# A change to a kernel

A Trainium2 kernel in raw Bass. Each change is traced through the code before it is run; then its result is given, and at the end why.

## The inputs

From the reference program:

~~~python
D_MODEL = 1024
BATCH = 1
SEQ = 1024
DEPTH = 1
DEC_BATCH = 8
DEC_SEQ = 8
PAST_LEN = 2048
PAGE_SIZE = 128
N_HEADS = 8
HEAD_DIM = 64
N_KV_HEADS = 2
GROUP = N_HEADS // N_KV_HEADS
ATTN_WIDTH = N_HEADS * HEAD_DIM
KV_WIDTH = N_KV_HEADS * HEAD_DIM
WINDOW = 128
BLOCK = WINDOW
POOL_WIDTH = D_MODEL // 2
POOL_WINDOWS = (2, 4, 8, 16)
N_POOL_GROUPS = len(POOL_WINDOWS)
POOL_GROUP_WIDTH = POOL_WIDTH // N_POOL_GROUPS
POOL_STATE = max(POOL_WINDOWS) - 1
D_FF = 4 * D_MODEL
N_BUCKETS = 32
MAX_DISTANCE = 128
RMS_EPS = 1e-6
NEG_INF = -1e30
IN_WIDTH = ATTN_WIDTH + 2 * KV_WIDTH + POOL_WIDTH + 2 * D_MODEL
SPLITS = (ATTN_WIDTH, ATTN_WIDTH + KV_WIDTH, ATTN_WIDTH + 2 * KV_WIDTH,
          ATTN_WIDTH + 2 * KV_WIDTH + POOL_WIDTH,
          ATTN_WIDTH + 2 * KV_WIDTH + POOL_WIDTH + D_MODEL)
kernel_name = "hybrid_swa_sink_pool_gated_decode_step"
_drawn_inputs = setup_inputs
def setup_inputs(seed: int = 0) -> dict:
    key = jax.random.key(seed)
    ks = jax.random.split(key, 24)
    nrm = lambda k, shape, s: jax.random.normal(k, shape, jnp.float32) * s
    n_pages = PAST_LEN // PAGE_SIZE
    del n_pages
    return {
        "x_prompt": nrm(ks[0], (BATCH, SEQ, D_MODEL), 1.0),
        "x_sample": nrm(ks[1], (DEC_BATCH, DEC_SEQ, D_MODEL), 1.0),
        "cache_k_win": nrm(ks[2], (DEPTH, DEC_BATCH, WINDOW, N_KV_HEADS, HEAD_DIM), 1.0),
        "cache_v_win": nrm(ks[3], (DEPTH, DEC_BATCH, WINDOW, N_KV_HEADS, HEAD_DIM), 1.0),
        "state_pool": nrm(ks[4], (DEPTH, DEC_BATCH, POOL_STATE, POOL_WIDTH), 1.0),
        "norm_pre_mix": 1.0 + nrm(ks[5], (DEPTH, D_MODEL), 0.05),
        "norm_post_mix": 1.0 + nrm(ks[6], (DEPTH, D_MODEL), 0.05),
        "norm_pre_mlp": 1.0 + nrm(ks[7], (DEPTH, D_MODEL), 0.05),
        "norm_post_mlp": 1.0 + nrm(ks[8], (DEPTH, D_MODEL), 0.05),
        "w_in": nrm(ks[9], (DEPTH, D_MODEL, IN_WIDTH), D_MODEL ** -0.5),
        "b_in": nrm(ks[10], (DEPTH, IN_WIDTH), 0.02),
        "attn_sinks": nrm(ks[11], (DEPTH, N_HEADS), 0.5),
        "rel_bias_table": nrm(ks[12], (N_BUCKETS, N_HEADS), 0.5),
        "w_attn_up": nrm(ks[13], (DEPTH, ATTN_WIDTH, D_MODEL), ATTN_WIDTH ** -0.5),
        "w_pool_grp": nrm(ks[14], (DEPTH, N_POOL_GROUPS, POOL_GROUP_WIDTH, POOL_GROUP_WIDTH), POOL_GROUP_WIDTH ** -0.5),
        "pool_scale": 1.0 + nrm(ks[15], (DEPTH, POOL_WIDTH), 0.1),
        "w_pool_up": nrm(ks[16], (DEPTH, POOL_WIDTH, D_MODEL), POOL_WIDTH ** -0.5),
        "w_out": nrm(ks[17], (DEPTH, D_MODEL, D_MODEL), D_MODEL ** -0.5),
        "w_mlp_up": nrm(ks[18], (DEPTH, D_MODEL, D_FF), D_MODEL ** -0.5),
        "w_mlp_down": nrm(ks[19], (DEPTH, D_FF, D_MODEL), D_FF ** -0.5),
    }
def setup_inputs(seed=0):
    import zlib
    import numpy as np
    out = dict(_drawn_inputs(seed))
    spreads = {}
    factors = {'b_in': 2.69, 'attn_sinks': 8.0}
    for name, (base, spread) in spreads.items():
        noise = np.random.default_rng([zlib.crc32(name.encode()), seed]).standard_normal(out[name].shape)
        drawn = base * np.exp(spread * noise) if base else spread * noise
        out[name] = __import__('jax').numpy.asarray(drawn.astype(out[name].dtype))
    for name, factor in factors.items():
        out[name] = (out[name] * factor).astype(out[name].dtype)
    return out
~~~

## The kernel

This version passes the check below. Parts that the changes do not touch are left out, as marked.

~~~python
import math
from contextlib import ExitStack
import numpy as np
import concourse.bass as bass
from concourse import mybir
D = 1024
SEQ = 1024
NB_DEC, T_DEC = 8, 8
SROWS = NB_DEC * T_DEC
ROWS = SEQ + SROWS
P = 128
KD = D // P
HEADS, HD, KVH = 8, 64, 2
GRP = HEADS // KVH
KVW = KVH * HD
AW = HEADS * HD
WIN = 128
PW = D // 2
PT_ = PW // P
PSTATE = 15
DFF = 4 * D
BUCKETS, MAXD = 32, 128
EPS = 1e-6
NEG = -1e30
IN_W = AW + 2 * KVW + PW + 2 * D
COL_K, COL_V, COL_UP = AW, AW + KVW, AW + 2 * KVW
COL_GA, COL_GP = COL_UP + PW, COL_UP + PW + D
CH = [(0, 384), (384, 384), (768, ROWS - 768)]
NC_ = len(CH)
NBLK = SEQ // P
RT = NBLK + 1
KXW = WIN + T_DEC
FB = 4
NFB = DFF // (FB * P)
FY = 3 * P
SCALE = HD ** -0.5
U_K, U_V, U_Q, U_UP = 0, 1, 2, 6
U_D = 10
U_E = U_D + 3 * KD
U_M = U_E + KD
N_UNITS = U_M + 8 * NFB
G_GATE0 = 3 * U_D
G_GRP = G_GATE0 + 6
G_D = G_GATE0 + 3 * PT_
G_E = G_D + 12 * KD
G_M = G_E + 3 * KD
UP_G, DOWN_G = 3 * FB, 3 * KD
N_GROUPS = G_M + (UP_G + DOWN_G) * NFB
LAST = NFB - 1
def g_in(n, c):
    return 2 * c + n if n < U_Q else 3 * n + c
def g_gate(j, x, c):
    return (G_GATE0 if j == 0 else G_D + 12 * j) + 3 * x + c
def g_mix(j, c, x):
    return G_D + 12 * j + 6 + 2 * c + x
def group_reader(g):
# ... lines 57 to 62 left out
    if g < G_D + 12:
        return "D"
    if g < G_E:
        return "A" if (g - G_D) % 12 < 6 else "D"
    if g < G_M:
        return "A"
    return "A" if (g - G_M) % (UP_G + DOWN_G) < UP_G else "D"
FREED = []
_n = {"A": 0, "D": 0}
for _g in range(N_GROUPS):
    _e = group_reader(_g)
    _n[_e] += 1
    FREED.append((_e, _n[_e]))
def unit_end(n):
    if n < U_D:
        return g_in(n, 2) + 1
    if n < U_E:
        j, x = divmod(n - U_D, 3)
        return g_gate(j, x, 2) + 1 if x < 2 else g_mix(j, 2, 1) + 1
    if n < U_M:
        return G_E + 2 * KD + (n - U_E) + 1
    blk, x = divmod(n - U_M, 8)
    base = G_M + (UP_G + DOWN_G) * blk
    if x < FB:
        return base + (2 * FB + x + 1 if blk == 0 else 3 * x + 3)
    v = x - FB
    return base + UP_G + (2 * KD + 2 * v + 2 if blk == LAST else 6 * v + 6)
def per_block(value_of, blk):
    if isinstance(blk, int):
        return value_of(blk)
    v1, v2 = value_of(1), value_of(2)
    return blk * (v2 - v1) + (2 * v1 - v2)
YCH = [(0, 512), (512, 384), (896, ROWS - 896)]
A_UNITS = 4 * GRP + 1
A_STEPS = A_UNITS + 4
FILL = 3 * (U_D - U_Q - 1)
assert A_STEPS == FILL == 21
POOL_PIECES = [(640, 384), (256, 384), (0, 256)]
def build(nc, I, O):
    f32, f32r = mybir.dt.float32, mybir.dt.float32r
    ALU, ACT = mybir.AluOpType, mybir.ActivationFunctionType
    ctx = ExitStack()
    with ctx:
        T = ROWS * 4
        def at(name, shape, off, dt=f32):
            return nc.alloc_sbuf_tensor_at(name, shape, dt, offset=16512 + off)
# ... lines 109 to 112 left out
        CON = A3 + 8704
        RING = CON + 5472
# ... lines 115 to 159 left out
        wo = at("wo", [P, KD, 2, D], R24, f32r)
# ... lines 161 to 167 left out
        acc = at("acc", [P, KD, ROWS], R24)
# ... lines 169 to 182 left out
        ps = ctx.enter_context(nc.psum_tensor("ps", [P, 8, 512], f32))
        bias_dram = nc.dram_tensor("bias_by_distance", [HEADS, FY], f32).ap()
        def sem(name):
            return ctx.enter_context(nc.semaphore(name))
        raw_in = [sem(f"raw_in{i}") for i in range(2)]
        w_hi, w_lo, done = sem("w_hi"), sem("w_lo"), sem("group_done")
        freed = {"A": sem("freed_by_scalar"), "D": sem("freed_by_vector")}
# ... lines 190 to 205 left out
        f_sq, f_hi, f_lo = sem("f_sq"), sem("f_hi"), sem("f_lo")
        y_t, y_h, y_p, y_ra, y_rd = (sem(n) for n in ("y_t", "y_h", "y_p", "y_ra", "y_rd"))
        y_out, moved_out, rows_out, state_out = (sem(n) for n in ("y_out", "moved_out", "rows_out", "state_out"))
        block = ctx.enter_context(nc.Block())
        def bank_of(g):
            return g % 2 if g < G_GATE0 else g % 4
        def before_in_bank(g):
            q = g - 1
            while q >= 0 and bank_of(q) != bank_of(g):
                q -= 1
            return q
        def slot(n):
            if U_E < n < U_M:
                s, i = wo, n - U_E
            elif U_M <= n < U_M + FB:
                s, i = wo, n - U_M
            elif n >= N_UNITS - 2:
                s, i = xw, n % 2
            else:
                s, i = wr, n % 2
            return s[:, i, 0, :], s[:, i, 1, :]
        def slot_free(n):
            if U_E < n <= U_M:
                return G_E
            if n < U_M + FB and n > U_M:
                return unit_end(U_E + n - U_M)
            if n == U_M + FB:
                return unit_end(U_E)
            if n == U_M + FB + 1:
                return G_E
            if n >= N_UNITS - 2:
                return unit_end(N_UNITS - 5)
            return unit_end(n - 2) if n >= 2 else 0
        def is_block(blk, n):
            return isinstance(blk, int) and blk == n
        def g_up(blk, j, c):
            return G_M + (UP_G + DOWN_G) * blk + (FB * c + j if is_block(blk, 0) else NC_ * j + c)
        def g_down(blk, m, c):
            return G_M + (UP_G + DOWN_G) * blk + UP_G + (KD * c + m if is_block(blk, LAST) else NC_ * m + c)
        def e_up(blk, j, c):
            return UP_G * blk + (FB * c + j if is_block(blk, 0) else NC_ * j + c)
        def ycs(c):
            return slice(YCH[c][0], YCH[c][0] + YCH[c][1])
        def cs(c):
            return slice(CH[c][0], CH[c][0] + CH[c][1])
        MAIN = [(j, c) for j in range(FB) for c in range(NC_)]
        DOWN = [(m, c) for m in range(KD) for c in range(NC_)]
        U_LASTD = U_M + 8 * LAST + FB
        STAGE3 = [(j, c) for c in range(2) for j in range(FB)]
        def y_tiles(c, m):
            a, b = YCH[c][0] // P, (YCH[c][0] + YCH[c][1] + P - 1) // P
            return [r for r in range(a, b) if min(r - a, 2) + 5 == m]
        def bank_up(blk, j, c):
            return bank_of(g_up(blk if isinstance(blk, int) else 1, j, c))
        def bank_down(blk, m, c):
            return bank_of(g_down(blk if isinstance(blk, int) else 1, m, c))
        def vcol(n):
            return {U_K: GRP, U_V: GRP + 1}.get(n, n - U_Q if n < U_UP else n)
        MX, MM, NM, DD, ES, LL, RR = range(7)
        def keys(u, x):
            if u == A_UNITS - 1:
                return 0, KXW
            return (WIN, WIN) if u % 4 == 0 and x % 2 == 0 else (0, 2 * WIN)
        def scores(x):
            return ps[:, 2 + x // 2, (x % 2) * 2 * WIN:(x % 2 + 1) * 2 * WIN]
        def o_place(u, part, half):
            if u < A_UNITS - 1:
                c0 = (2 * (u % 4) + half) * P
                return qo[:, part, u // 4, c0:c0 + P], ps[:, 7, half * P:(half + 1) * P]
            c0 = SEQ + half * 4 * T_DEC
            dst = qo[:, part, :, c0:c0 + 4 * T_DEC].rearrange("p i (b t) -> p i b t", t=T_DEC)
            src = ps[:, 7, half * P:(half + 1) * P].rearrange("p (b i t) -> p i b t", b=4, i=GRP)
            return dst, src
        @block.sync
        def _(sp):
            def unit(n, s):
                sp.dma_start(raw[:, s, :], I["weights"][n]).then_inc(raw_in[s], 16)
            def x_load(r):
                if r < NBLK:
                    sp.dma_start(xrow[:, r, :], I["x_prompt"][0, r * P:(r + 1) * P, :]).then_inc(x_in[r], 16)
                else:
                    sp.dma_start(xrow_s[:, :], I["x_sample"].rearrange("b t n -> (b t) n")).then_inc(x_in[r], 16)
# ... lines 288 to 306 left out
            for r in range(RT):
                sp.wait_ge(y_ra, r + 1)
                sp.wait_ge(y_rd, r + 1)
                if r < NBLK:
# ... lines 311 to 315 left out
        def _(pool):
# ... lines 317 to 319 left out
            pool.affine_select(out=ident[:, :], in_=ident[:, :], compare_op=ALU.not_equal, fill=1.0,
                               base=0, pattern=[[-1, P]], channel_multiplier=1).then_inc(ident_set, 1)
            pool.memset(brow[:, :], NEG).then_inc(consts, 1)
            pool.memset(anti[:, :], 0.0).then_inc(zeroed, 1)
            pool.memset(ones[:, :], 1.0).then_inc(consts, 1)
            pool.wait_ge(zeroed, 2)
            pool.affine_select(out=anti[:, :], in_=anti[:, :], compare_op=ALU.not_equal, fill=1.0,
                               base=1 - P, pattern=[[1, P]], channel_multiplier=1).then_inc(consts, 1)
            pool.dma_start(vcache[:, :, :], I["cache_v_win"][0].rearrange("b s g d -> s b (g d)")).then_inc(late_in, 16)
            pool.dma_start(sink[:, :], I["attn_sinks"].to_broadcast([P, HEADS])).then_inc(src_in, 16)
# ... lines 330 to 363 left out
            def chained(ins):
                steps[0] += 1
                ins.then_inc(pl, 1)
                pool.wait_ge(pl, steps[0])
            def window(src, scratch, w, width, at_col):
                span, cur, n, i = 1, src, width + w - 1, 0
                base = at_col - (w - 1)
                while span < w:
                    n -= span
                    chained(pool.tensor_tensor(scratch[i % 2](0, n), cur(base + span, n), cur(base, n), ALU.add))
                    cur, base, span, i = scratch[i % 2], 0, 2 * span, i + 1
                return cur
            pool.wait_ge(late_in, 16 * 3)
            pool.wait_ge(pads, 1)
            EXT = PSTATE + T_DEC
# ... lines 379 to 406 left out
            def add_product_squares(c, m):
                if m:
                    pool.wait_ge(e_sq, KD * c + m + 1)
                    if m > 1:
                        pool.wait_ge(e_add, 7 * c + m - 1)
                    total, square, w = (ssa, sqa, CH[c][1]) if c < NC_ else (ssy, sqy, YCH[c - NC_][1])
                    pool.tensor_tensor(total[:, 0:w], total[:, 0:w], square[m % 2][:, 0:w], ALU.add).then_inc(e_add, 1)
            def add_h_squares(c, k):
                if k:
                    pool.wait_ge(n_sq, KD * c + k + 1)
                    if k > 1:
                        pool.wait_ge(n_add, 7 * c + k - 1)
                    w = CH[c][1]
                    pool.tensor_tensor(ssb[:, 0:w], ssb[:, 0:w], sqb[k % 2][:, 0:w], ALU.add).then_inc(n_add, 1)
# ... lines 421 to 444 left out
        def _(act):
            def split(n):
                act.wait_ge(raw_in[n % 2], 16 * (n // 2 + 1))
                if slot_free(n):
                    act.wait_ge(done, slot_free(n))
                act.activation(slot(n)[0], raw[:, n % 2, :], ACT.Copy).then_inc(w_hi, 1)
            def x_stats(r):
                n = P if r < NBLK else SROWS
                src = xrow[:, r, :] if r < NBLK else xrow_s[:, :]
                act.wait_ge(x_in[r], 16)
                act.wait_ge(x_sd, r + 1)
                act.activation(xsq[0:n, :], src, ACT.Square, accum_out=ss[0:n, r:r + 1]).then_inc(x_ss, 1)
                act.wait_ge(x_ss, r + 1)
                act.activation(rs[0:n, r:r + 1], ss[0:n, r:r + 1], ACT.Sqrt, bias=eps[0:n], scale=1.0 / D).then_inc(x_sd, 1)
            def x_high(r):
                n = P if r < NBLK else SROWS
                act.wait_ge(x_t, r + 1)
                src = ps[:, 2 + 2 * (r % 2):4 + 2 * (r % 2), :].rearrange("p a (k n) -> p (a k) n", n=P)
                act.activation(xn[:, 0, :, r * P:r * P + n], src[:, :, 0:n], ACT.Copy).then_inc(x_hi, 1)
# ... lines 464 to 557 left out
            def gate(j, x, c):
                g = g_gate(j, x, c)
                act.wait_ge(done, g + 1)
                if j:
                    act.wait_ge(mixed, 3 * (j - 1) + c + 1)
                act.activation((sga, sgp)[x][:, cs(c)], ps[:, bank_of(g), 0:CH[c][1]], ACT.Sigmoid,
                               bias=vec[:, 10 + KD * x + j:11 + KD * x + j]).then_inc(freed["A"], 1)
                if c == 0:
                    split(U_D + 3 * j + x + 1)
# ... lines 567 to 588 left out
            for c in range(NC_):
                act.activation(xn[:, 0, 0:KD - 1, cs(c)], mix[:, 0:KD - 1, cs(c)], ACT.Copy).then_inc(m_hi, 1)
                if c == 0:
                    split(U_E)
            for c in range(NC_):
                act.wait_ge(mixed, 3 * (KD - 1) + c + 1)
                act.activation(xn[:, 0, KD - 1, cs(c)], mix[:, KD - 1, cs(c)], ACT.Copy).then_inc(m_hi, 1)
            split(U_E + 1)
            def product_square(c, m, src):
                total, square, w = (ssa, sqa, CH[c][1]) if c < NC_ else (ssy, sqy, YCH[c - NC_][1])
                if m == 0 and c:
                    act.wait_ge(n_sum, 2 * c - 1 if c <= NC_ else NC_ + c)
                if m >= 3:
                    act.wait_ge(e_add, 7 * c + m - 2)
                dst = total if m == 0 else square[m % 2]
                act.activation(dst[:, 0:w], src, ACT.Square).then_inc(e_sq, 1)
            def root(s, w, dst=rstd):
                act.wait_ge(n_sum, s + 1)
                act.activation(dst[:, 0:w], ps[:, 4, 0:w], ACT.Sqrt, bias=eps, scale=1.0 / D).then_inc(n_sd, 1)
            def norm_part(c, m):
                w = CH[c][1]
                if m == 0:
                    root(2 * c, w)
                elif m <= 4:
                    for k in (2 * m - 2, 2 * m - 1):
                        act.wait_ge(n_h, KD * c + k + 1)
                        if k == 0 and c == 0:
                            act.wait_ge(state_out, 16 * 2)
                        if k == 0 and c:
                            act.wait_ge(n2_lo, KD * c)
                        if k >= 3:
                            act.wait_ge(n_add, 7 * c + k - 2)
                        act.activation((ssb if k == 0 else sqb[k % 2])[:, 0:w], hh[:, k, cs(c)], ACT.Square).then_inc(n_sq, 1)
                elif m == 5:
                    root(2 * c + 1, w)
                else:
                    for k in range(4 * (m - 6), 4 * (m - 5)):
                        act.wait_ge(n2_t, KD * c + k + 1)
                        act.activation(xn[:, 0, k, cs(c)], sqb[k % 2][:, 0:w], ACT.Copy).then_inc(n2_hi, 1)
            def hidden(blk, j, c):
                g, e, w = g_up(blk, j, c), e_up(blk, j, c), CH[c][1]
                f = sqa[(NC_ * j + c if not isinstance(blk, int) else e) % 2][:, 0:w]
                act.wait_ge(done, g + 1)
                if isinstance(blk, int) and e < 2:
                    act.wait_ge(e_add, 7 * NC_)
                else:
                    act.wait_ge(f_lo, e - 1)
                act.activation(f, ps[:, bank_up(blk, j, c), 0:w], ACT.Relu).then_inc(freed["A"], 1)
                act.wait_ge(freed["A"], per_block(lambda b: FREED[g_up(b, j, c)][1], blk))
                act.activation(f, f, ACT.Square).then_inc(f_sq, 1)
                act.wait_ge(f_sq, e + 1)
                act.activation(ff[:, 0, j, cs(c)], f, ACT.Copy).then_inc(f_hi, 1)
            def split_mlp(blk, x):
                n = U_M + x
                act.wait_ge(raw_in[n % 2], per_block(lambda b: 16 * ((U_M + 8 * b + x) // 2 + 1), blk))
                act.wait_ge(done, per_block(lambda b: unit_end(U_M + 8 * b + x - 2), blk))
                act.activation(wr[:, n % 2, 0, :], raw[:, n % 2, :], ACT.Copy).then_inc(w_hi, 1)
            for st in range(NC_ + 1):
                for m in range(KD):
                    if st < NC_:
                        g = G_E + KD * st + m
                        act.wait_ge(done, g + 1)
                        product_square(st, m, ps[:, bank_of(g), 0:CH[st][1]])
                        act.activation(hh[:, m, cs(st)], ps[:, bank_of(g), 0:CH[st][1]], ACT.Copy).then_inc(freed["A"], 1)
                    else:
                        hidden(0, *STAGE3[m])
                    if st == 0 and m < 6:
                        split(U_E + 2 + m)
                    if st == 2 and 2 <= m < 2 + FB:
                        split(U_M + m - 2)
                    if st == 3 and m in (2, 3):
                        split(U_M + FB + m - 2)
                    if st:
                        norm_part(st - 1, m)
            for j in range(FB):
                hidden(0, j, 2)
            for x in (6, 7, 8):
                act.wait_ge(done, g_down(0, 2 * (x - 5), 0) + 1)
                split_mlp(0, x) if x < 8 else split_mlp(1, 0)
            def mlp_block(blk):
                for j, c in MAIN:
                    hidden(blk, j, c)
                    if c == 0:
                        split_mlp(blk, j + 1)
                for x in (5, 6, 7, 8):
                    act.wait_ge(done, per_block(lambda b: G_M + 36 * b + UP_G + 6 * (x - 5) + 1, blk))
                    split_mlp(blk, x) if x < 8 else split_mlp(blk + 1, 0)
            with act.Fori(1, LAST) as blk:
                mlp_block(blk)
            for j, c in MAIN:
                hidden(LAST, j, c)
                if c == 0:
                    split(U_M + 8 * LAST + j + 1)
            def y_part(c, m):
                if m == 0:
                    root(2 * NC_ + c, YCH[c][1], rsy)
                for r in y_tiles(c, m):
                    n = min(P, ROWS - r * P)
                    act.wait_ge(y_p, r + 1)
                    act.activation(yrow[0:n, r, 0:D // 2], ps[0:n, 4 + 2 * (r % 2), :], ACT.Copy).then_inc(y_ra, 1)
            split(U_LASTD + 1)
            for st in range(NC_ + 1):
                for m in range(KD):
                    if st < NC_:
                        g = g_down(LAST, m, st)
                        act.wait_ge(freed["D"], FREED[g][1])
                        product_square(NC_ + st, m, acc[:, m, ycs(st)])
                    if st == 0 and m in (0, 1):
                        split(U_LASTD + 2 + m)
                    if st:
                        y_part(st - 1, m)
        @block.vector
        def _(dve):
            def lo(n):
                dve.wait_ge(w_hi, n + 1)
                hi_, lo_ = slot(n)
                dve.tensor_tensor(lo_, raw[:, n % 2, :], hi_.bitcast(f32), ALU.subtract).then_inc(w_lo, 1)
            steps = [0]
            def chained(ins):
                steps[0] += 1
                ins.then_inc(dvs, 1)
                dve.wait_ge(dvs, steps[0])
            def x_scale(r):
                n = P if r < NBLK else SROWS
                x = xrow[:, r, :] if r < NBLK else xrow_s[:, :]
                dve.wait_ge(x_sd, r + 2)
                dve.reciprocal(rs[0:n, r:r + 1], rs[0:n, r:r + 1]).then_inc(x_rs, 1)
                dve.wait_ge(x_rs, r + 1)
                dve.scalar_tensor_tensor(out=x, in0=x, scalar=rs[0:n, r:r + 1], in1=gbc[0:n, :],
                                         op0=ALU.mult, op1=ALU.mult).then_inc(x_n, 1)
            def x_low(r):
                n = P if r < NBLK else SROWS
                dve.wait_ge(x_hi, r + 1)
                src = ps[:, 2 + 2 * (r % 2):4 + 2 * (r % 2), :].rearrange("p a (k n) -> p (a k) n", n=P)
                dve.tensor_tensor(xn[:, 1, :, r * P:r * P + n], src[:, :, 0:n],
                                  xn[:, 0, :, r * P:r * P + n].bitcast(f32), ALU.subtract).then_inc(x_lo, 1)
            his = [0]
            def in_group(n, c):
# ... lines 727 to 735 left out
                if c == NC_ - 1:
                    new = src[:, w - SROWS:w]
                    if n == U_K:
                        dve.tensor_scalar(kf[:, :], src[:, w - SROWS - WIN:w], b, None, ALU.add).then_inc(kf_r, 1)
                        dve.wait_ge(kc_r, 1)
                        dve.tensor_scalar(kxT[:, :, WIN:], new.rearrange("p (b s) -> p b s", s=T_DEC), b, None, ALU.add)
                    else:
                        dve.tensor_scalar(qs[:, :, n - U_Q, :], new.rearrange("p (b s) -> p b s", s=T_DEC), b, None, ALU.add)
                dve.scalar_tensor_tensor(out=dst[:, 1, cs(c)], in0=src, scalar=b, in1=dst[:, 0, cs(c)].bitcast(f32),
                                         op0=ALU.add, op1=ALU.subtract).then_inc(freed["D"], 1)
            dve.wait_ge(gbc_in, 16)
            x_scale(0)
# ... lines 748 to 850 left out
            def mix_group(j, c):
                w = CH[c][1]
                ga = g_mix(j, c, 0)
                dve.wait_ge(done, ga + 2)
                dve.wait_ge(freed["A"], FREED[g_gate(j, 1, c)][1])
                dve.tensor_tensor(sga[:, cs(c)], ps[:, bank_of(ga), 0:w], sga[:, cs(c)], ALU.mult).then_inc(freed["D"], 1)
                dve.tensor_tensor(sgp[:, cs(c)], ps[:, bank_of(ga + 1), 0:w], sgp[:, cs(c)], ALU.mult).then_inc(freed["D"], 1)
                dve.wait_ge(freed["D"], FREED[ga + 1][1])
                dve.tensor_tensor(mix[:, j, cs(c)], sga[:, cs(c)], sgp[:, cs(c)], ALU.add).then_inc(mixed, 1)
            def mix_low(c, k0, k1, count):
                dve.wait_ge(m_hi, count)
                dve.tensor_tensor(xn[:, 1, k0:k1, cs(c)], mix[:, k0:k1, cs(c)], xn[:, 0, k0:k1, cs(c)].bitcast(f32),
                                  ALU.subtract).then_inc(m_lo, 1)
# ... lines 864 to 878 left out
            lo(U_E + 1)
            mix_low(1, KD - 1, KD, NC_ + 2)
            def invert(s, w, r=rstd):
                dve.wait_ge(n_sd, s + 1)
                dve.reciprocal(r[:, 0:w], r[:, 0:w]).then_inc(n_rs, 1)
                dve.wait_ge(n_rs, s + 1)
            def norm_part(c, m):
                w = CH[c][1]
                if m == 0:
                    invert(2 * c, w)
                elif m <= 4:
                    for k in (2 * m - 2, 2 * m - 1):
                        h = hh[:, k, cs(c)]
                        dve.scalar_tensor_tensor(out=h, in0=h, scalar=vec[:, V_G1 + k:V_G1 + k + 1], in1=rstd[:, 0:w],
                                                 op0=ALU.mult, op1=ALU.mult).then_inc(n_t, 1)
                    for k in (2 * m - 2, 2 * m - 1):
                        h = hh[:, k, cs(c)]
                        dve.wait_ge(n_t, KD * c + k + 1)
                        dve.wait_ge(xr_t, KD * c + k + 1)
                        dve.tensor_tensor(h, h, ps[:, 5 + k % 2, 0:w], ALU.add).then_inc(n_h, 1)
                elif m == 5:
                    invert(2 * c + 1, w)
                else:
                    for k0 in (4 * (m - 6), 4 * (m - 6) + 2):
                        for k in (k0, k0 + 1):
                            if k >= 2:
                                dve.wait_ge(n2_lo, KD * c + k - 1)
                            dve.scalar_tensor_tensor(out=sqb[k % 2][:, 0:w], in0=hh[:, k, cs(c)],
                                                     scalar=vec[:, V_G2 + k:V_G2 + k + 1], in1=rstd[:, 0:w],
                                                     op0=ALU.mult, op1=ALU.mult).then_inc(n2_t, 1)
                        for k in (k0, k0 + 1):
                            dve.wait_ge(n2_hi, KD * c + k + 1)
                            dve.tensor_tensor(xn[:, 1, k, cs(c)], sqb[k % 2][:, 0:w], xn[:, 0, k, cs(c)].bitcast(f32),
                                              ALU.subtract).then_inc(n2_lo, 1)
            def hidden_low(blk, j, c):
                e, w = e_up(blk, j, c), CH[c][1]
                f = sqa[(NC_ * j + c if not isinstance(blk, int) else e) % 2][:, 0:w]
                dve.wait_ge(f_hi, e + 1)
                dve.tensor_tensor(ff[:, 1, j, cs(c)], f, ff[:, 0, j, cs(c)].bitcast(f32), ALU.subtract).then_inc(f_lo, 1)
            def lo_mlp(blk, x):
                n = U_M + x
                dve.wait_ge(w_hi, blk * 8 + (n + 1))
                dve.tensor_tensor(wr[:, n % 2, 1, :], raw[:, n % 2, :], wr[:, n % 2, 0, :].bitcast(f32), ALU.subtract)\
                    .then_inc(w_lo, 1)
            def gather(blk, m, c):
                g, w = g_down(blk, m, c), (YCH if is_block(blk, LAST) else CH)[c][1]
                dve.wait_ge(done, g + 1)
                src = ps[:, bank_down(blk, m, c), 0:w]
                a = acc[:, m, ycs(c) if is_block(blk, LAST) else cs(c)]
                if is_block(blk, 0):
                    dve.tensor_copy(a, src).then_inc(freed["D"], 1)
                else:
                    dve.tensor_tensor(a, a, src, ALU.add).then_inc(freed["D"], 1)
            for st in range(NC_ + 1):
                for m in range(KD):
                    if st == NC_:
                        hidden_low(0, *STAGE3[m])
                    if st == 0 and m < 6:
                        lo(U_E + 2 + m)
                    if st == 0 and m == 2:
                        mix_low(2, 0, KD - 1, NC_)
                        mix_low(2, KD - 1, KD, NC_ + 3)
                    if st == 2 and 2 <= m < 2 + FB:
                        lo(U_M + m - 2)
                    if st == 3 and m in (2, 3):
                        lo(U_M + FB + m - 2)
                    if st:
                        if m == 0:
                            dve.wait_ge(freed["A"], FREED[G_E + KD * st - 1][1])
                        norm_part(st - 1, m)
            for j in range(FB):
                hidden_low(0, j, 2)
            for m, c in DOWN:
                gather(0, m, c)
                if m % 2 == 0 and m and c == 0:
                    x = FB + m // 2 + 1
                    lo_mlp(0, x) if x < 8 else lo_mlp(1, 0)
            def mlp_block(blk):
                for j, c in MAIN:
                    hidden_low(blk, j, c)
                    if c == 0:
                        lo_mlp(blk, j + 1)
                for m, c in DOWN:
                    gather(blk, m, c)
                    if m % 2 == 0 and c == 0:
                        x = FB + m // 2 + 1
                        lo_mlp(blk, x) if x < 8 else lo_mlp(blk + 1, 0)
# ... lines 966 to 972 left out
            def y_part(c, m):
                w = YCH[c][1]
                if m == 0:
                    invert(2 * NC_ + c, w, rsy)
                elif m <= 4:
                    for k in (2 * m - 2, 2 * m - 1):
                        a = acc[:, k, ycs(c)]
                        dve.scalar_tensor_tensor(out=a, in0=a, scalar=vec[:, V_G3 + k:V_G3 + k + 1], in1=rsy[:, 0:w],
                                                 op0=ALU.mult, op1=ALU.mult).then_inc(y_t, 1)
                    for k in (2 * m - 2, 2 * m - 1):
                        dve.wait_ge(y_t, KD * c + k + 1)
                        h = hh[:, k, ycs(c)]
                        dve.tensor_tensor(h, h, acc[:, k, ycs(c)], ALU.add).then_inc(y_h, 1)
                for r in y_tiles(c, m):
                    n = min(P, ROWS - r * P)
                    dve.wait_ge(y_p, r + 1)
                    dve.tensor_copy(yrow[0:n, r, D // 2:D], ps[0:n, 5 + 2 * (r % 2), :]).then_inc(y_rd, 1)
            for st in range(NC_ + 1):
                for m in range(KD):
                    if st < NC_:
# ... lines 993 to 998 left out
        def _(pe):
            def need(n):
                pe.wait_ge(w_lo, n + 1)
            def bank_free(g):
                q = before_in_bank(g)
                if q >= 0:
                    pe.wait_ge(freed[FREED[q][0]], FREED[q][1])
            def products(out, terms, inc):
                last = len(terms) - 1
                for i, ((wh, wl), (rh, rl)) in enumerate(terms):
                    pe.matmul(out, wh, rh, start=(i == 0), stop=False)
                    pe.matmul(out, wh, rl, start=False, stop=False)
                    mm = pe.matmul(out, wl, rh, start=False, stop=(i == last))
                if inc:
                    mm.then_inc(done, 1)
            def wtile(n, k, sl=slot):
                h, l = sl(n)
                return h[:, k * P:(k + 1) * P], l[:, k * P:(k + 1) * P]
            def rows(t, k, c):
                return t[:, 0, k, cs(c)], t[:, 1, k, cs(c)]
            def full_group(g, n, c):
                bank_free(g)
                products(ps[:, bank_of(g), 0:CH[c][1]], [(wtile(n, k), rows(xn, k, c)) for k in range(KD)], True)
            def turn(out, src, n=P):
                return pe.transpose(out, src, ident[0:n, 0:n])
            def x_turn(r):
                n = P if r < NBLK else SROWS
                pe.wait_ge(x_n, r + 1)
                if r >= 2:
                    pe.wait_ge(x_lo, r - 1)
                for k in range(KD):
                    src = xrow[:, r, k * P:(k + 1) * P] if r < NBLK else xrow_s[:, k * P:(k + 1) * P]
                    mm = turn(ps[:, 2 + 2 * (r % 2) + k // 4, (k % 4) * P:(k % 4) * P + n], src, n)
                mm.then_inc(x_t, 1)
# ... lines 1033 to 1037 left out
            pe.wait_ge(tab_in, 32)
            pe.matmul(ps[0:HEADS, 7, 0:P], table[:, :], onehot[:, :], start=True, stop=True).then_inc(brow_p, 1)
            x_turn(2)
            pe.wait_ge(vec_r, 1)
# ... lines 1042 to 1046 left out
            def kv_group(n, c):
                need(n)
                pe.wait_ge(x_lo, min(3 * c + 3, RT))
                full_group(g_in(n, c), n, c)
            kv_group(U_K, 0)
# ... lines 1052 to 1156 left out
            def turn_outputs(u):
                pe.wait_ge(o_norm, u + 1)
                if u:
                    pe.wait_ge(o_lo, 2 * u)
                for half in range(2):
                    mm = turn(ps[:, 7, half * P:(half + 1) * P], orow[:, half, :, :].rearrange("p g d -> p (g d)"))
                mm.then_inc(o_t, 1)
# ... lines 1164 to 1175 left out
            def gate_groups(j):
                for x in range(2):
                    need(U_D + 3 * j + x)
                    for c in range(NC_):
                        full_group(g_gate(j, x, c), U_D + 3 * j + x, c)
# ... lines 1181 to 1213 left out
            def feature_sum(s, src, w):
                if s:
                    pe.wait_ge(n_sd, s)
                pe.matmul(ps[:, 4, 0:w], ones[:, :], src[:, 0:w], start=True, stop=True).then_inc(n_sum, 1)
            def x_again(c, m):
                c0, w = CH[c]
                if 1 <= m <= 4:
                    for k in (2 * m - 2, 2 * m - 1):
                        if k == 0:
                            pe.wait_ge(xr_in, 16 * min(3 * c + 3, RT))
                        if KD * c + k >= 2:
                            pe.wait_ge(n_h, KD * c + k - 1)
                        for r in range((w + P - 1) // P):
                            n = min(P, w - r * P)
                            src = xre[:, k, c0 + r * P:c0 + r * P + P] if n == P else xre_s[:, k, :]
                            mm = turn(ps[:, 5 + k % 2, r * P:r * P + n], src, n)
                        mm.then_inc(xr_t, 1)
            def norm_sums(c, m):
                if m == 0:
                    pe.wait_ge(e_add, 7 * (c + 1))
                    feature_sum(2 * c, ssa, CH[c][1])
                elif m == 5:
                    pe.wait_ge(n_add, 7 * (c + 1))
                    feature_sum(2 * c + 1, ssb, CH[c][1])
            def up_group(blk, j, c, n):
                g = g_up(blk, j, c)
                if isinstance(blk, int):
                    bank_free(g)
                    h, l = slot(n)
                else:
                    q1 = before_in_bank(g_up(1, j, c))
                    assert FREED[q1][0] == FREED[before_in_bank(g_up(2, j, c))][0]
                    pe.wait_ge(freed[FREED[q1][0]], per_block(lambda b: FREED[before_in_bank(g_up(b, j, c))][1], blk))
                    h, l = wr[:, n % 2, 0, :], wr[:, n % 2, 1, :]
                products(ps[:, bank_up(blk, j, c), 0:CH[c][1]],
                         [((h[:, k * P:(k + 1) * P], l[:, k * P:(k + 1) * P]), rows(xn, k, c)) for k in range(KD)], True)
            def down_group(blk, m, c, n):
                g = g_down(blk, m, c)
                col, w = (ycs(c), YCH[c][1]) if is_block(blk, LAST) else (cs(c), CH[c][1])
                if isinstance(blk, int):
                    bank_free(g)
                    h, l = slot(n)
                else:
                    q1 = before_in_bank(g_down(1, m, c))
                    pe.wait_ge(freed[FREED[q1][0]], per_block(lambda b: FREED[before_in_bank(g_down(b, m, c))][1], blk))
                    h, l = wr[:, n % 2, 0, :], wr[:, n % 2, 1, :]
                a = [slice(k * 2 * P + (m % 2) * P, k * 2 * P + (m % 2) * P + P) for k in range(FB)]
                products(ps[:, bank_down(blk, m, c), 0:w],
                         [((h[:, a[k]], l[:, a[k]]), (ff[:, 0, k, col], ff[:, 1, k, col])) for k in range(FB)], True)
            for st in range(NC_ + 1):
                for m in range(KD):
                    if st:
                        x_again(st - 1, m)
                    if st < NC_:
                        if m == 0:
                            pe.wait_ge(m_lo, 2 * st + 2)
                        if st == 0:
                            need(U_E + m)
                        full_group(G_E + KD * st + m, U_E + m, st)
                    else:
                        j, c = STAGE3[m]
                        if c == 0:
                            need(U_M + j)
                        if j == 0:
                            pe.wait_ge(n2_lo, KD * (c + 1))
                        up_group(0, j, c, U_M + j)
                    if st:
                        norm_sums(st - 1, m)
            pe.wait_ge(n2_lo, KD * NC_)
            for j in range(FB):
                up_group(0, j, 2, U_M + j)
            for m, c in DOWN:
                if m % 2 == 0 and c == 0:
                    need(U_M + FB + m // 2)
                if m == 0:
                    pe.wait_ge(f_lo, e_up(0, FB - 1, c) + 1)
                down_group(0, m, c, U_M + FB + m // 2)
            def mlp_block(blk):
                for j, c in MAIN:
                    if c == 0:
                        pe.wait_ge(w_lo, blk * 8 + (U_M + j + 1))
                    up_group(blk, j, c, U_M + j)
                for m, c in DOWN:
                    if m % 2 == 0 and c == 0:
                        pe.wait_ge(w_lo, blk * 8 + (U_M + FB + m // 2 + 1))
                    if m == 0:
                        pe.wait_ge(f_lo, e_up(blk, FB - 1, c) + 1)
                    down_group(blk, m, c, U_M + FB + m // 2)
            with pe.Fori(1, LAST) as blk:
# ... lines 1303 to 1305 left out
                if c == 0:
                    need(n)
                up_group(LAST, j, c, n)
            def y_part(c, m):
                if m == 0:
                    pe.wait_ge(e_add, 7 * (NC_ + c + 1))
                    if c:
                        pe.wait_ge(y_ra, YCH[c][0] // P)
                    feature_sum(2 * NC_ + c, ssy, YCH[c][1])
                for r in y_tiles(c, m):
                    n = min(P, ROWS - r * P)
                    pe.wait_ge(y_h, KD * (c + 1))
                    pe.wait_ge(n_sd, 2 * NC_ + c + 1)
                    if r >= 2:
                        pe.wait_ge(y_ra, r - 1)
                        pe.wait_ge(y_rd, r - 1)
                    for k in range(KD):
                        mm = turn(ps[0:n, 4 + 2 * (r % 2) + k // 4, (k % 4) * P:(k % 4 + 1) * P],
                                  hh[:, k, r * P:r * P + n])
                    mm.then_inc(y_p, 1)
            for st in range(NC_ + 1):
                for m in range(KD):
                    if st < NC_:
# ... lines 1329 to 1331 left out
                        if m == 0:
                            pe.wait_ge(f_lo, e_up(LAST, FB - 1, min(st + 1, 2)) + 1)
                        down_group(LAST, m, st, n)
                    if st:
                        y_part(st - 1, m)
def bucket_onehot():
    half = BUCKETS // 2
    out = np.zeros((BUCKETS, WIN), np.float32)
    for n in range(WIN):
        d = WIN - 1 - n
        b = d if d < half else min(BUCKETS - 1, half + int(math.log(d / half) / math.log(MAXD / half) * (BUCKETS - half)))
        out[b, n] = 1.0
    return out
def query_perm():
    out = np.zeros((32, P), np.float32)
    for p in range(P):
        i, t = (p // T_DEC) % GRP, p % T_DEC
        out[i * T_DEC + T_DEC - 1 - t, p] = 1.0
    return out
def inv_count():
    return np.array([[1.0 / min(n + 1, 2 ** (t + 1)) for t in range(PT_) for n in range(16)]], np.float32)
def vector_rows(x):
    b = x["b_in"][0]
    q = b[:AW].reshape(KVH, GRP, HD).transpose(1, 0, 2).reshape(-1)
    parts = [q, b[AW:], x["norm_pre_mix"][0], x["norm_post_mix"][0], x["norm_pre_mlp"][0], x["norm_post_mlp"][0],
             x["pool_scale"][0]]
    return np.concatenate(parts).reshape(-1, P)
def sink_rows(x):
    return np.repeat(x["attn_sinks"][0].reshape(KVH, GRP).T, T_DEC, axis=0)
def weight_units(x):
    def by_tile(w):
        k, n = w.shape
        return w.reshape(k // P, P, n // P, P).transpose(2, 1, 0, 3)
# ... lines 1365 to 1376 left out
_INS = ["x_prompt", "x_sample", "cache_k_win", "cache_v_win", "state_pool", "norm_pre_mix", "attn_sinks",
        "rel_bias_table", "w_pool_grp"]
_OUTS = [("y_prompt", (1, SEQ, D)), ("y_sample", (NB_DEC, T_DEC, D)),
# ... lines 1380 to 1383 left out
def kernel(**inputs):
# ... lines 1385 to 1392 left out
    given.update(weights=weight_units(x), vectors=vector_rows(x), sink_rows=_np.ascontiguousarray(sink_rows(x)),
                 bucket_onehot=bucket_onehot(), query_perm=query_perm(), inv_count=inv_count())
    for name, a in given.items():
        arrays[f"in_{name}"] = a
        ins[name] = nc.dram_tensor(f"in_{name}", a.shape, _mybir.dt.from_np(a.dtype), kind="ExternalInput").ap()
    for name, shape in _OUTS:
        outs[name] = nc.dram_tensor(f"out_{name}", shape, _mybir.dt.float32, kind="ExternalOutput").ap()
# ... lines 1400 to 1403 left out
~~~

## The check

Each version is built for the chip and then run in the instruction-level simulator with its race detector on. The run must end, and the outputs must be finite and agree with the reference within bounds. A version can fail by a data race, a semaphore race, a deadlock, NaN or inf, wrong values, a read of memory that it has not written, or a refusal by the build. The simulator fills memory that was never written with NaN and refuses most reads of bytes that still belong to an earlier tile.

## Change 1, to the kernel above

~~~diff
--- before.py
+++ after.py
@@ -66,6 +66,8 @@
         return "A" if (g - G_D) % 12 < 6 else "D"
     if g < G_M:
         return "A"
+    if g < G_M + UP_G + DOWN_G:
+        return "A" if g - G_M in range(2 * FB) or g - G_M in range(2 * FB + 4, UP_G + 4) else "D"
     return "A" if (g - G_M) % (UP_G + DOWN_G) < UP_G else "D"
 FREED = []
 _n = {"A": 0, "D": 0}
@@ -84,7 +86,7 @@
     blk, x = divmod(n - U_M, 8)
     base = G_M + (UP_G + DOWN_G) * blk
     if x < FB:
-        return base + (2 * FB + x + 1 if blk == 0 else 3 * x + 3)
+        return base + (2 * FB + 4 + x + 1 if blk == 0 else 3 * x + 3)
     v = x - FB
     return base + UP_G + (2 * KD + 2 * v + 2 if blk == LAST else 6 * v + 6)
 def per_block(value_of, blk):
@@ -218,17 +220,17 @@
             if U_E < n < U_M:
                 s, i = wo, n - U_E
             elif U_M <= n < U_M + FB:
-                s, i = wo, n - U_M
+                s, i = wo, n - U_M + 4
             elif n >= N_UNITS - 2:
                 s, i = xw, n % 2
             else:
                 s, i = wr, n % 2
             return s[:, i, 0, :], s[:, i, 1, :]
         def slot_free(n):
-            if U_E < n <= U_M:
+            if U_E < n < U_M:
                 return G_E
-            if n < U_M + FB and n > U_M:
-                return unit_end(U_E + n - U_M)
+            if U_M <= n < U_M + FB:
+                return unit_end(U_E + n - U_M + 4)
             if n == U_M + FB:
                 return unit_end(U_E)
             if n == U_M + FB + 1:
@@ -239,8 +241,12 @@
         def is_block(blk, n):
             return isinstance(blk, int) and blk == n
         def g_up(blk, j, c):
-            return G_M + (UP_G + DOWN_G) * blk + (FB * c + j if is_block(blk, 0) else NC_ * j + c)
+            if is_block(blk, 0):
+                return G_M + FB * c + j + (4 if c == 2 else 0)
+            return G_M + (UP_G + DOWN_G) * blk + NC_ * j + c
         def g_down(blk, m, c):
+            if is_block(blk, 0) and m < 2:
+                return G_M + 2 * FB + (2 * c + m if c < 2 else 4 + FB + m)
             return G_M + (UP_G + DOWN_G) * blk + UP_G + (KD * c + m if is_block(blk, LAST) else NC_ * m + c)
         def e_up(blk, j, c):
             return UP_G * blk + (FB * c + j if is_block(blk, 0) else NC_ * j + c)
@@ -249,12 +255,14 @@
         def cs(c):
             return slice(CH[c][0], CH[c][0] + CH[c][1])
         MAIN = [(j, c) for j in range(FB) for c in range(NC_)]
+        EARLY = [(m, c) for c in range(2) for m in range(2)]
         DOWN = [(m, c) for m in range(KD) for c in range(NC_)]
+        DOWN0 = [(0, 2), (1, 2)] + DOWN[6:]
         U_LASTD = U_M + 8 * LAST + FB
         STAGE3 = [(j, c) for c in range(2) for j in range(FB)]
-        def y_tiles(c, m):
-            a, b = YCH[c][0] // P, (YCH[c][0] + YCH[c][1] + P - 1) // P
-            return [r for r in range(a, b) if min(r - a, 2) + 5 == m]
+        Y_AT = {(2, 1): [0], (2, 3): [1], (2, 5): [2], (2, 7): [3], (3, 0): [4], (3, 1): [5], (3, 2): [6], (3, 6): [7, 8]}
+        def y_chunk(r):
+            return max(c for c in range(NC_) if YCH[c][0] <= r * P)
         def bank_up(blk, j, c):
             return bank_of(g_up(blk if isinstance(blk, int) else 1, j, c))
         def bank_down(blk, m, c):
@@ -651,14 +659,16 @@
                         product_square(st, m, ps[:, bank_of(g), 0:CH[st][1]])
                         act.activation(hh[:, m, cs(st)], ps[:, bank_of(g), 0:CH[st][1]], ACT.Copy).then_inc(freed["A"], 1)
                     else:
+                        if m >= 6:
+                            norm_part(st - 1, m)
                         hidden(0, *STAGE3[m])
                     if st == 0 and m < 6:
                         split(U_E + 2 + m)
-                    if st == 2 and 2 <= m < 2 + FB:
-                        split(U_M + m - 2)
+                    if st == 2 and m >= 4:
+                        split(U_M + m - 4)
                     if st == 3 and m in (2, 3):
                         split(U_M + FB + m - 2)
-                    if st:
+                    if st and (st < NC_ or m < 6):
                         norm_part(st - 1, m)
             for j in range(FB):
                 hidden(0, j, 2)
@@ -682,7 +692,7 @@
             def y_part(c, m):
                 if m == 0:
                     root(2 * NC_ + c, YCH[c][1], rsy)
-                for r in y_tiles(c, m):
+                for r in Y_AT.get((c + 1, m), []):
                     n = min(P, ROWS - r * P)
                     act.wait_ge(y_p, r + 1)
                     act.activation(yrow[0:n, r, 0:D // 2], ps[0:n, 4 + 2 * (r % 2), :], ACT.Copy).then_inc(y_ra, 1)
@@ -882,15 +892,16 @@
                 dve.wait_ge(n_sd, s + 1)
                 dve.reciprocal(r[:, 0:w], r[:, 0:w]).then_inc(n_rs, 1)
                 dve.wait_ge(n_rs, s + 1)
-            def norm_part(c, m):
+            def norm_part(c, m, added=False):
                 w = CH[c][1]
                 if m == 0:
                     invert(2 * c, w)
-                elif m <= 4:
+                elif m <= 4 and not added:
                     for k in (2 * m - 2, 2 * m - 1):
                         h = hh[:, k, cs(c)]
                         dve.scalar_tensor_tensor(out=h, in0=h, scalar=vec[:, V_G1 + k:V_G1 + k + 1], in1=rstd[:, 0:w],
                                                  op0=ALU.mult, op1=ALU.mult).then_inc(n_t, 1)
+                elif m <= 4:
                     for k in (2 * m - 2, 2 * m - 1):
                         h = hh[:, k, cs(c)]
                         dve.wait_ge(n_t, KD * c + k + 1)
@@ -931,6 +942,8 @@
                     dve.tensor_tensor(a, a, src, ALU.add).then_inc(freed["D"], 1)
             for st in range(NC_ + 1):
                 for m in range(KD):
+                    if st and m not in (0, 5):
+                        norm_part(st - 1, m)
                     if st == NC_:
                         hidden_low(0, *STAGE3[m])
                     if st == 0 and m < 6:
@@ -938,17 +951,20 @@
                     if st == 0 and m == 2:
                         mix_low(2, 0, KD - 1, NC_)
                         mix_low(2, KD - 1, KD, NC_ + 3)
-                    if st == 2 and 2 <= m < 2 + FB:
-                        lo(U_M + m - 2)
+                    if st == 2 and m >= 4:
+                        lo(U_M + m - 4)
                     if st == 3 and m in (2, 3):
                         lo(U_M + FB + m - 2)
                     if st:
                         if m == 0:
                             dve.wait_ge(freed["A"], FREED[G_E + KD * st - 1][1])
-                        norm_part(st - 1, m)
+                        if m < 6:
+                            norm_part(st - 1, m, added=True)
+            for m, c in EARLY:
+                gather(0, m, c)
             for j in range(FB):
                 hidden_low(0, j, 2)
-            for m, c in DOWN:
+            for m, c in DOWN0:
                 gather(0, m, c)
                 if m % 2 == 0 and m and c == 0:
                     x = FB + m // 2 + 1
@@ -983,7 +999,7 @@
                         dve.wait_ge(y_t, KD * c + k + 1)
                         h = hh[:, k, ycs(c)]
                         dve.tensor_tensor(h, h, acc[:, k, ycs(c)], ALU.add).then_inc(y_h, 1)
-                for r in y_tiles(c, m):
+                for r in Y_AT.get((c + 1, m), []):
                     n = min(P, ROWS - r * P)
                     dve.wait_ge(y_p, r + 1)
                     dve.tensor_copy(yrow[0:n, r, D // 2:D], ps[0:n, 5 + 2 * (r % 2), :]).then_inc(y_rd, 1)
@@ -1262,8 +1278,6 @@
                          [((h[:, a[k]], l[:, a[k]]), (ff[:, 0, k, col], ff[:, 1, k, col])) for k in range(FB)], True)
             for st in range(NC_ + 1):
                 for m in range(KD):
-                    if st:
-                        x_again(st - 1, m)
                     if st < NC_:
                         if m == 0:
                             pe.wait_ge(m_lo, 2 * st + 2)
@@ -1278,11 +1292,17 @@
                             pe.wait_ge(n2_lo, KD * (c + 1))
                         up_group(0, j, c, U_M + j)
                     if st:
+                        x_again(st - 1, m)
                         norm_sums(st - 1, m)
+            need(U_M + FB)
+            for m, c in EARLY:
+                if m == 0:
+                    pe.wait_ge(f_lo, e_up(0, FB - 1, c) + 1)
+                down_group(0, m, c, U_M + FB)
             pe.wait_ge(n2_lo, KD * NC_)
             for j in range(FB):
                 up_group(0, j, 2, U_M + j)
-            for m, c in DOWN:
+            for m, c in DOWN0:
                 if m % 2 == 0 and c == 0:
                     need(U_M + FB + m // 2)
                 if m == 0:
@@ -1309,12 +1329,12 @@
             def y_part(c, m):
                 if m == 0:
                     pe.wait_ge(e_add, 7 * (NC_ + c + 1))
-                    if c:
-                        pe.wait_ge(y_ra, YCH[c][0] // P)
+                    if c == 2:
+                        pe.wait_ge(y_ra, 3)
                     feature_sum(2 * NC_ + c, ssy, YCH[c][1])
-                for r in y_tiles(c, m):
+                for r in Y_AT.get((c + 1, m), []):
                     n = min(P, ROWS - r * P)
-                    pe.wait_ge(y_h, KD * (c + 1))
+                    pe.wait_ge(y_h, KD * (y_chunk(r) + 1))
                     pe.wait_ge(n_sd, 2 * NC_ + c + 1)
                     if r >= 2:
                         pe.wait_ge(y_ra, r - 1)
~~~

### Trace

1. Hunks in diff order.
 - `group_reader`, `unit_end`: block 0's group numbering gains four early down groups at offsets 8..11.
 - `slot`: up units U_M..U_M+3 move from `wo` indices 0..3 to 4..7. `slot_free` follows.
 - `g_up`, `g_down`: block 0 numbers, PSUM banks 0..3.
 - `EARLY`, `DOWN0`, `Y_AT`, `y_chunk`: new schedules.
 - ACT: stage 3 order, up splits moved to st 2 m 4..7, `Y_AT` tiles.
 - DVE: `norm_part` divided, early gathers into `acc`, `Y_AT` tiles.
 - PE: `x_again` after the group, early down groups, `DOWN0`, changed `y_ra` and `y_h` waits (banks 4..7).

2. Numbering: G_M = 162. Up c=0,1 take 162..169. EARLY takes 170,171 (c=0) and 172,173 (c=1). Up c=2 is 162+8+j+4 = 174..177. Down (0,2),(1,2) are 178,179, and m=2 starts at 162+12+6 = 180. All 36 numbers are used once. Readers are A for offsets 0..7 and 12..15, otherwise D, as `hidden` and `gather` issue them. Per block 12 A and 24 D remain, so `per_block` stays linear. `done` follows PE order 170..173, 174..177, 178 on. Closed.

3. Do the early down groups have inputs? `need(U_M + FB)` precedes them. The f_lo waits are `e_up(0,3,0)+1` = 4 and `e_up(0,3,1)+1` = 8, and `hidden_low` runs c=0 then c=1. (0,2) waits for 12. Units for m=2,4,6 are still needed at c==0. Unit U_M+4 ends at G_M+18, after 178 and 179. Closed.

4. Do early gathers hit live weights? `acc` and `wo` both start at R24. A `wo` index is 2*1024*4 = 8192 bytes; an `acc` row is 1088*4 = 4352. acc[0..1] cover 0..8703, in indices 0 and 1. Index 1 held U_E+1, whose last read is before group 170 is done. acc[7] ends at 34816, inside index 4 (32768..40959), but is gathered after up c=2. No clash with `acc`.

5. What else lies over indices 4..7? The offsets of `ff`, `xn` and `hh` are left out, but their sizes follow from their indexing. `xn[:, part, k, cs(c)]` is 2*8*4352 = 69632. `hh` is 34816, `acc` 34816, and `ff[:, part, j, cs(c)]` 2*4*4352 = 34816. These sum to 174080 and are all live inside the MLP loop. `wr` (2*2*4096 = 16384) and `raw` (8192) are live as well: 198656. The Trainium skill's SBUF page gives 224 KiB active per partition, 229376; offsets begin at 16512, leaving 212864. At most 14208 bytes remain beside these buffers.

6. Can `wo` beyond `acc` be private? `wo` spans 8*8192 = 65536, so 65536 - 34816 = 30720 bytes lie past `acc`, above 14208. At least 16512 bytes must lie on `xn`, `hh`, `wr`, `raw` or `ff`. During the G_E groups, indices 1..7 are read together with `xn`, while `hh` is written and U_E sits in `wr`; `raw` receives units. Only `ff`, first written in stage 3, is left as the partner. In fact `CON = A3 + 8704` and `RING = CON + 5472`, with 174080 below A3 and 24576 of ring, give 212832, 32 bytes under the limit. That suggests `ff` at R24+34816. The old code fits: indices 4..7 were dead after G_E, and up weights stood in 0..3 under `acc`, unwritten until the up groups ended.

7. Trace stage 3 with `ff` at R24+34816. Unit U_M is now index 4: high half 32768..36863, low 36864..40959. `hidden(0,0,0)` ends with `act.activation(ff[:, 0, j, cs(c)], f, ACT.Copy)`, bytes 34816..36351, inside U_M's high half. `up_group(0,0,1,U_M)` reads that half at m=4 and `up_group(0,0,2,U_M)` reads it again later. DVE's `hidden_low(0,0,0)` writes ff[:,1,0,0:384] at 34816+4*4352 = 52224, in index 6 (49152..57343), unit U_M+2, read by `up_group(0,2,0)` at m=2. The exact bytes rest on the inferred offset; an overlap of at least 16512 bytes does not.

8. Is each pair ordered? PE's up (0,0,1), group 166, waits through `bank_free` for group 162's freed count, which is on the Relu into `f`, before the copy to `ff`. Its other waits are `n2_lo` >= 16 and an old `w_lo`. None covers `f_hi` or `f_lo`, and ACT's copy waits only for `done` >= 163 and for its own `f_sq`. The copy therefore races PE's reads. DVE's low write waits for `f_hi`, and PE's group 164 waits for nothing after it. Both are unordered. For c=2, PE has passed the early `f_lo` waits, so those reads are ordered after the write and take activations as weights.

9. Norm part: DVE scales pair m, adds later in the same m, and PE's `x_again(m)` follows its group. The add waits on `xr_t`, which needs an older `n_h`. ACT's `norm_part` for m>=6 precedes `hidden`, matching DVE's new order. No cycle shows.

10. Output tail: feature_sum for c=1 at (2,0) drops its `y_ra` wait, but no tile has used bank 4 yet. Could root 7 overwrite `rsy` early? ACT first waits for gather (0,2), which follows DVE's `y_t` waits to 8. For c=2, `y_ra` >= 3 frees bank 4 from tile 2. Tile 4 waits for `y_h` 16; tiles 7 and 8 wait for 24. Closed.

11. Ranking: numbering, semaphores and the tail hold. The relocation of live up weights onto `ff` does not: stage 3 writes race PE's weight reads, before any final output can be compared. The forecast is a data race, with wrong values behind it.

Verdict before the run: it fails with a data race (chance of passing: 7 in 100).

### Result

The version failed with a data race.

~~~text
RaceCondition: Single-core race (core 0)
READ(wo_95) without proper synchronization with prior op WRITE(ff_106) which is DVE instruction #549, but this READ is only synchronized with DVE instructions through #539.
Prior Instruction I-2960 : DVE TensorTensor wait:S[f_hi]>=1 out=[dt.float32r@ff_106_set+4352:[[8704, 128], [1, 384]]] in=[dt.float32@sqa0_98_set:[[384, 128], [1, 384]], dt.float32@ff_106_set:[[8704, 128], [1, 384]]] op=AluOpType.subtract  update:S[f_lo]++1
Current Instruction I-7741 :  PE Matmult out=[dt.float32@ps_set:[[4096, 128], [1, 384]]] in=[dt.float32r@xn_49_set:[[17408, 128], [1, 384]], dt.float32r@wo_95_set+13312:[[16384, 128], [1, 128]]] start_tensor_calc=False stop_tensor_calc=False tile_size=(128, 128) tile_position=(0, 0) 
~~~

## Trying a fix

Steps 7 and 8 found it. `wo_95_set+13312` is index 6's low half, unit U_M+2 in group 164. `ff_106_set+4352` is `hidden_low(0,0,0)`'s low write. Live up weights must avoid `ff` and early `acc` bytes: `wo` 1..3 plus idle `wr` slot 1 do.

~~~diff
--- before.py
+++ after.py
@@ -220,6 +220,6 @@
             if U_E < n < U_M:
                 s, i = wo, n - U_E
-            elif U_M <= n < U_M + FB:
-                s, i = wo, n - U_M + 4
+            elif U_M <= n < U_M + FB - 1:
+                s, i = wo, n - U_M + 1
             elif n >= N_UNITS - 2:
                 s, i = xw, n % 2
@@ -230,9 +230,9 @@
             if U_E < n < U_M:
                 return G_E
-            if U_M <= n < U_M + FB:
-                return unit_end(U_E + n - U_M + 4)
+            if U_M <= n < U_M + FB - 1:
+                return unit_end(U_E + n - U_M + 1)
             if n == U_M + FB:
                 return unit_end(U_E)
-            if n == U_M + FB + 1:
+            if n == U_M + FB - 1:
                 return G_E
             if n >= N_UNITS - 2:
@@ -667,10 +667,11 @@
                     if st == 2 and m >= 4:
                         split(U_M + m - 4)
-                    if st == 3 and m in (2, 3):
-                        split(U_M + FB + m - 2)
+                    if st == 3 and m == 2:
+                        split(U_M + FB)
                     if st and (st < NC_ or m < 6):
                         norm_part(st - 1, m)
             for j in range(FB):
                 hidden(0, j, 2)
+            split(U_M + FB + 1)
             for x in (6, 7, 8):
                 act.wait_ge(done, g_down(0, 2 * (x - 5), 0) + 1)
@@ -954,6 +955,6 @@
                     if st == 2 and m >= 4:
                         lo(U_M + m - 4)
-                    if st == 3 and m in (2, 3):
-                        lo(U_M + FB + m - 2)
+                    if st == 3 and m == 2:
+                        lo(U_M + FB)
                     if st:
                         if m == 0:
@@ -965,4 +966,5 @@
             for j in range(FB):
                 hidden_low(0, j, 2)
+            lo(U_M + FB + 1)
             for m, c in DOWN0:
                 gather(0, m, c)
~~~

Up weights now fill `wo` bytes 8192..32767 and `wr` slot 1. Early gathers end at byte 7423, and `ff` likely starts at 34816. U_M+5 reuses slot 1 only after `done` reaches 178, and its split and `lo` still precede group 180, which needs it. The risks are left-out load code that relied on the earlier `w_lo`, a hidden tenant of slot 1, and a fault that this race hid. A pass is likely. Chance of passing: 84 in 100.

The patched version passed the check.

The passing run confirms that weights in `wo` indices 1..3 and `wr` slot 1 clear the reported overlap, and it met none of the risks forecast; the patched version was not run on a chip. This cures the fault rather than quieting the check. It gives up the split of `U_M + FB + 1` during stage 3, which now follows the c=2 up groups. The early down groups and the rest of the change stay. That `ff` starts at 34816 was a guess at left-out offsets. No hunk was tested alone.

## Why change 1 failed

The deciding rule comes from the two buffers sharing bytes: a write to shared bytes by another engine than the reader needs a wait or a barrier that orders it after the last read of the old contents, or the read's contents must live elsewhere. In the kernel before, `i = n - U_M` kept the up weights clear of the bytes of `ff`.

On a chip. The Trainium skill's architecture page calls unsynced concurrent access a real hazard, and the c=2 up groups reuse the overwritten weights after `f_lo` 8.

The trace in hindsight. The forecast was right. Steps 6 and 7 decided it: the byte budget forces `wo` onto a live buffer, and `hidden_low(0,0,0)` lands in index 6. Step 8's "waits only" leaves out the `e_add` wait in `hidden`, which does not order the copy after PE's reads. Step 6's `ff` base (34816 bytes past `R24`) was a guess from left-out offsets. The message bounds that base to elements 8577..9087 of `wo`; the guess, 8704, lies inside. So the overlap is settled. The reported write waits for `f_hi`, so step 8's ACT write had run by then, and the bounded base puts its start in unit `U_M`'s high half. Step 8 is wrong that this copy races PE's reads. Before group 166 PE runs `x_again(2, 3)`, whose `n_h` waits (19 and 20) need DVE adds that come after `hidden_low(0, 0, 0)`, which itself waits for `f_hi` 1. So group 166 reads after the copy and takes activations as weights. Group 164 comes before those waits, so DVE's low write is unordered with its reads, as reported. The run stopped before the wrong weights of group 166 and of c=2. The patched version holds `U_M` at index 1, clear of the copy. Step 10's gather order rests partly on left-out lines.

To carry over. When weights move to another index of an overlaid buffer, compare their bytes with every buffer written while they are still read, and find a wait that orders each write after the last read. Where offsets are hidden, sum the simultaneously live buffers to see whether an overlap is forced.
